# A change to a kernel

A Trainium2 kernel in raw Bass. Each change is traced through the code before it is run; then its result is given, and at the end why.

## The inputs

From the reference program:

~~~python
D_MODEL = 1024
BATCH = 1
SEQ = 512
DEPTH = 1
CHUNK = 64
N_META = 16
EPS = 1e-6
POOL_WIDTH = 512
POOL_GROUPS = 4
POOL_GROUP_DIM = POOL_WIDTH // POOL_GROUPS
POOL_WINDOWS = (2, 4, 8, 16)
GLA_HEADS = 4
GLA_DK = 64
GLA_DV = 128
GLA_KEY = GLA_HEADS * GLA_DK
GLA_VAL = GLA_HEADS * GLA_DV
GLA_GATE_RANK = 16
GLA_TAU = 16.0
D_FF = 4 * D_MODEL
IN_SIZES = (POOL_WIDTH, GLA_KEY, GLA_KEY, GLA_VAL, GLA_VAL, GLA_GATE_RANK, D_MODEL, D_MODEL)
N_IN = sum(IN_SIZES)
IN_SPLITS = [int(s) for s in np.cumsum(IN_SIZES)[:-1]]
MEM_LEN = 256
D_MIX = D_MODEL
D_RWKV = D_MIX // 2
D_CONV = D_MIX - D_RWKV
RWKV_HEAD = 64
RWKV_HEADS = D_RWKV // RWKV_HEAD
CONV_WIDTH = 31
DECAY_LORA = 64
AAA_LORA = 64
MV_LORA = 32
GATE_LORA = 128
XA_HEADS = 4
XA_HEAD_DIM = D_MODEL // XA_HEADS
D_FF_2 = -(-8 * D_MODEL // (3 * 256)) * 256
RMS_EPS = 1e-6
LN_EPS = 1e-5
GN_EPS = 64e-5
DECAY_SCALE = math.exp(-0.5)
N_RWKV_COLS = 3 * D_RWKV + DECAY_LORA + AAA_LORA + GATE_LORA
def setup_inputs(seed=0):
    out = dict(first_inputs(seed))
    for name, value in second_inputs(seed + 1).items():
        if name != "x":
            out[name + "_2"] = value
    return out
def setup_inputs(seed=0):
    import zlib
    import numpy as np
    out = dict(_drawn_inputs(seed))
    spreads = {}
    factors = {'b_gate': 3.307, 'gla_norm': 2.672, 'conv_ln_b_2': 4.667, 'k_k_2': 5.777, 'lnx_b_2': 5.768}
    for name, (base, spread) in spreads.items():
        noise = np.random.default_rng([zlib.crc32(name.encode()), seed]).standard_normal(out[name].shape)
        drawn = base * np.exp(spread * noise) if base else spread * noise
        out[name] = __import__('jax').numpy.asarray(drawn.astype(out[name].dtype))
    for name, factor in factors.items():
        out[name] = (out[name] * factor).astype(out[name].dtype)
    return out
~~~

## The kernel

This version passes the check below. Parts that the changes do not touch are left out, as marked.

~~~python
import concourse.bass as bass
from concourse import mybir
from contextlib import ExitStack
import math
P = 128
UNIT = 2048
DECAY = math.exp(-0.5)
CSH = 26
LAST = {1: 30, 2: 30, 3: 30 - CSH}
PFIRST = 3
LAG = 1
VECS = [("norm_mix", 8), ("pool_scale", 4), ("b_gate", 2), ("gla_norm", 4), ("norm_ffn", 8), ("norm_final", 8),
# ... lines 13 to 39 left out
    def t(tag, w, r0, nk, cols, width=128, kind="T"):
        u.append((tag, w, r0, nk, tuple(cols), width, kind))
    def pair(tag, w, c0, n, nk=8, r0=0):
        for i in range(n):
            t(tag, w, r0, nk, (c0 + 256 * i, c0 + 256 * i + 128))
# ... lines 45 to 66 left out
    for half, tag in enumerate(("wa", "wb")):
# ... lines 68 to 75 left out
        nt = 8 if g < 2 else 6
# ... lines 77 to 82 left out
UNITS = unit_list()
# ... lines 84 to 86 left out
    def up(self, sem, key, by=1):
        self.total[sem] = self.total.get(sem, 0) + by
        self.value[key] = (sem, self.total[sem])
        return self.handle(sem), by
# ... lines 91 to 105 left out
    def wait_ge(self, *keys):
        for key in keys:
            if key is None or self.value is None:
                continue
            sem, n = self.value[key]
            if n > self.seen.get(sem, 0):
                self.seen[sem] = n
                self.raw.wait_ge(self.book.handle(sem), n)
    def up(self, *key):
        stage = key[1] if key[0] == "mm" else key[0]
        return self.book.up(self.letter + "_" + stage.split(".")[0], key)
    def landed(self, sem, *key):
        return self.book.up("d_" + sem, key, 16)
    def mm(self, out_, l, x, start=True, stop=True):
        return self.raw.matmul(out_, l, x, start=start, stop=stop)
    def tr(self, out_, in_, idn):
        return self.raw.transpose(out_, in_, idn)
    def act(self, out_, in_, fn, scale=1.0, bias=0.0):
        return self.raw.activation(out_, in_, fn, bias=bias, scale=scale)
    def cp(self, out_, in_, scale=1.0):
        return self.raw.activation(out_, in_, mybir.ActivationFunctionType.Copy, scale=scale)
    def tt(self, out_, a, b, o):
        return self.raw.tensor_tensor(out_, a, b, o)
# ... lines 129 to 132 left out
    def stt(self, out_, a, s, b, o1, o2):
        return self.raw.scalar_tensor_tensor(out=out_, in0=a, scalar=s, in1=b, op0=o1, op1=o2)
    def dma(self, dst, src):
        return self.raw.dma_start(dst, src)
class Plan:
    def __init__(self):
        self.steps, self.bank, self.before = [], {}, {}
        self.pools = {"D": [0, 1, 2], "M": [3, 4, 5, 6, 7]}
        self.user = {}
        self.done = set()
        self.bgs, self.pace, self.rate, self.weight = [], {}, 1, {}
        self.unit, self.loaded, self.cut = 0, set(), set()
# ... lines 145 to 147 left out
    def put(self, *step):
        self.steps.append(step)
    def take(self, pool, *key):
        b = self.pools[pool].pop(0)
        self.bank[key], self.before[key] = b, self.user.get(b)
        self.user[b] = key
    def rel(self, pool, *key):
        self.pools[pool].append(self.bank[key])
# ... lines 156 to 173 left out
    def load(self, n):
        if n < len(UNITS) and n not in self.loaded:
            self.loaded.add(n)
            self.put("load", n)
    def split(self, n):
        if n < len(UNITS) and n not in self.cut:
            self.cut.add(n)
            self.put("split", n)
    def next_unit(self, tag):
        n = self.unit
        self.unit += 1
        assert UNITS[n][0] == tag, (UNITS[n], tag)
        self.load(n)
        self.load(n + 1)
        self.split(n)
        self.split(n + 1)
        self.load(n + 2)
        return n
    def tile(self, n, j, i, meta=False):
        tag = UNITS[n][0]
        self.take("D", "t." + tag, i)
        if meta:
            self.take("D", "t." + tag + "_m", i)
        self.put("mm", n, j, i, 0)
        self.step(mid=True)
        self.put("mm", n, j, i, 1)
        if meta:
            self.put("mmm", n, j, i)
        self.put("ev." + tag, i)
        self.rel("D", "t." + tag, i)
        if meta:
            self.rel("D", "t." + tag + "_m", i)
        self.step()
# ... lines 207 to 213 left out
    def pair(self, n, i0, meta=False):
        tag = UNITS[n][0]
        for j in range(2):
            self.take("D", "t." + tag, i0 + j)
        for k in range(UNITS[n][3]):
            self.put("ko", n, i0, k)
        if meta:
            for j in range(2):
                self.take("M", "t." + tag + "_m", i0 + j)
                self.put("mmm", n, j, i0 + j)
    def pair_end(self, n, i0, meta=False):
        tag = UNITS[n][0]
        for j in range(2):
            self.put("ev." + tag, i0 + j)
            if meta:
                self.rel("M", "t." + tag + "_m", i0 + j)
            self.rel("D", "t." + tag, i0 + j)
            self.step()
    def cols(self, name, pool="D"):
        self.take(pool, name + ".c")
        self.put("cols", name)
        self.rel(pool, name + ".c")
    def spread(self, name, pool="D"):
        self.take(pool, name + ".s")
        self.put("spread", name)
        self.rel(pool, name + ".s")
def schedule():
    pl = Plan()
    put, mark, has = pl.put, pl.mark, pl.has
# ... lines 243 to 319 left out
    pl.pair(n, 0, meta=True)
# ... lines 321 to 324 left out
    pl.pair_end(n, 0, meta=True)
# ... lines 326 to 333 left out
        pl.tile(n, j, j, meta=True)
    n = pl.next_unit("lr")
    pl.tile(n, 0, 0, meta=True)
# ... lines 337 to 340 left out
    for uu in range(2):
# ... lines 342 to 351 left out
    pl.rate = 2
    for uu in range(2):
# ... lines 354 to 357 left out
        for uu in range(cnt):
# ... lines 359 to 364 left out
    for uu in range(2):
# ... lines 366 to 368 left out
    for uu in range(4):
# ... lines 370 to 374 left out
        for uu in range(4):
# ... lines 376 to 385 left out
        for uu in range(4):
# ... lines 387 to 451 left out
    pl.pace[cv1], pl.pace[cv2] = 4, 3
    pl.weight[cv1], pl.weight[cv2] = 2, 2
    pl.rate = 2
    def lag():
        for _ in range(LAG):
# ... lines 457 to 585 left out
    pl.pace[prep] = 3
    pl.begin(prep, bg_head(0, 0), bg_head(0, 1), bg_head(1, 0), bg_head(1, 1), bg_fin())
    due = None
    for uu in range(1, 7):
# ... lines 590 to 619 left out
    pl.rate = 2
# ... lines 621 to 626 left out
        for uu in range(2):
# ... lines 628 to 646 left out
    pl.pools["M"].append(pl.pools["D"].pop(0))
    pl.begin(bg_out())
# ... lines 649 to 660 stand in the diff
    n = pl.next_unit("wb")
# ... lines 662 to 668 left out
    pl.cols("o2.rs")
    pl.spread("o2.rs")
# ... lines 671 to 677 stand in the diff
        n = pl.next_unit("km")
        for j in range(2):
            pl.tile(n, j, 2 * uu + j)
    for uu in range(4):
# ... lines 682 to 711 left out
    pl.pace[bga] = 3
# ... lines 713 to 721 left out
    pl.rate = 1
    for uu in range(1, 4):
        n = pl.next_unit("wq")
        for j in range(2):
# ... lines 726 to 730 left out
            put("ev.wq", i)
            mark("q", i)
# ... lines 733 to 767 stand in the diff
    f32, f32r, u8 = mybir.dt.float32, mybir.dt.float32r, mybir.dt.uint8
    ALU, ACT = mybir.AluOpType, mybir.ActivationFunctionType
    MUL, ADD, SUB, MAX, MIN, POW = ALU.mult, ALU.add, ALU.subtract, ALU.max, ALU.min, ALU.pow
    pl = schedule()
    ctx = ExitStack()
    with ctx:
# ... lines 774 to 778 left out
        V = sb("vecs_sb", [P, NV + 34])
        C = sb("cf_sb", [P, NCF])
        U = sb("cu_sb", [P, NCU], u8)
        mh = sb("mh", [P, 8, 16])
# ... lines 783 to 811 left out
        def F(s, n=512):
            return ZF[:, s * 512:s * 512 + n]
        def R(s, n=512):
            return ZR[:, s * 512:s * 512 + n]
        def vec(name, i=0):
            c = vcol(name) + i
            return V[:, c:c + 1]
        def mat(name):
            i = MATS.index(name)
            return C[:, i * 128:(i + 1) * 128]
# ... lines 822 to 836 left out
        def c64(x):
# ... lines 838 to 847 stand in the diff
        lrs, vmeta, gup_sb, khm = F(70, 528)[0:16, :], F(33)[0:16, :], F(72)[0:16, 0:256], F(72)[0:16, 256:512]
        ACC, TMP, RSTD, TMP2 = F(66), F(67), F(68), F(69)
# ... lines 850 to 855 left out
        ov = out.rearrange("(k p) t -> p k t", p=P)
        YS = [F(8 + i) for i in range(8)]
# ... lines 858 to 876 left out
        ZC = [ZF[:, 47 * 512 + 542 * i:47 * 512 + 542 * (i + 1)] for i in range(4)]
# ... lines 878 to 884 left out
        AC = [F(48 + i) for i in range(8)]
# ... lines 886 to 892 left out
        def mem_hl(k):
            ks = slice((k % 2) * 256, (k % 2) * 256 + 256)
            return R(32 + k // 2)[:, ks], R([36, 37, 40, 41][k // 2])[:, ks]
        def pr_ap(h, tt):
# ... lines 897 to 904 stand in the diff
            z = hp % 3
# ... lines 906 to 916 left out
        STAT = {
# ... lines 918 to 921 left out
            "mid.b": (ACC, [TMP, TMP2], 512, 128, "ones1024", 28, 0.0, RSTD),
            "conv.n": (F(58), [F(45), F(46)], 512, 128, "ones512", 52, 1e-5, F(51)),
# ... lines 924 to 939 stand in the diff
            return max(1, STAT[s][2] // 128)
        def tn_of(s):
            c = STAT[s][5]
            return tn[0:STAT[s][3], c:c + nt_of(s)]
# ... lines 944 to 950 stand in the diff
        def used(n):
# ... lines 952 to 955 left out
            if tag in ("v", "vm"):
# ... lines 957 to 963 stand in the diff
                return R(34 + k), R(39 + k), ("in.mx", k)
            if tag == "go":
                return R(62 + k), R(29 + k), ("in.os", k)
            if tag == "wo":
                return R(8 + k), R(16 + k), ("in.m", k)
            if tag == "f1":
                return R(24 + k), R(32 + k), ("ffn.u", k)
            if tag == "f2":
                return R(40 + k), R(48 + k), ("ffn.h", i // 8 * 8 + k)
            if tag in ("cv", "p"):
                return R(8 + k), R(16 + k), ("mid.x", k)
            if tag == "wa":
                return (*cat_hl(k), ("cat", k))
            if tag == "wb":
                return R(RO[k]), R(KS[k]), ("fin.out", k)
# ... lines 979 to 989 stand in the diff
        prep_done = lambda hp: [("prep.P", hp), ("prep.t", hp, 2)]
# ... lines 991 to 996 left out
        def run(e, table):
            for what, *a in pl.steps:
# ... lines 999 to 1013 stand in the diff
                tag, nk = UNITS[n][0], UNITS[n][3]
                K = ("t." + tag, i)
                if half == 0:
# ... lines 1017 to 1022 stand in the diff
                for k in range(8):
                    dense(n, j, ps(*K), k, (muh[:, k, :], mul_[:, k, :], ("in.ms", k)), 16, K)
            def kt(n, j, i, k):
# ... lines 1026 to 1029 left out
            def ko(n, i0, k):
# ... lines 1031 to 1036 left out
            def rows(n, i, name):
# ... lines 1038 to 1042 left out
                for k in range(8):
                    rh, rl = WH[n % 2][:, k * 256:k * 256 + 256], WL[n % 2][:, k * 256:k * 256 + 256]
                    if name == "m":
                        xh, xl, key = muh[:, k, :], mul_[:, k, :], ("in.ms", k)
                    else:
                        xh, xl, key = operand(UNITS[n][0], i, k)
                        xh, xl = xh[:, t0:t0 + w], xl[:, t0:t0 + w]
                    e.wait_ge(("w.lo", n, k // 4), key)
                    e.mm(b[0:w, 0:256], xh, rh, start=(k == 0), stop=False)
                    e.mm(b[0:w, 0:256], xh, rl, start=False, stop=False)
# ... lines 1053 to 1063 stand in the diff
                b, o = ps(s + ".s"), tn_of(s)
                e.wait_ge(freed(s + ".s"), (s + ".rt",))
                for i in range(nt_of(s)):
                    t = e.mm(b[:, i * 128:i * 128 + n], o[:, i:i + 1].to_broadcast([n, 128]), ident[0:n, 0:n])
                t.then_inc(*e.up("mm", s + ".s"))
            def gla_gate(i, h):
                n0, n1, _, _ = gate_parts(i, h)
# ... lines 1071 to 1131 left out
                e.mm(ps("in.mx", g)[:, :], pmx[:, g * 128:(g + 1) * 128], F(43 + g)).then_inc(*e.up("mm", "in.mx", g))
# ... lines 1133 to 1141 left out
                e.mm(ps("prep.w", hp)[:, :], wau_sb[0:64, hs], F(36)[0:64, :]).then_inc(*e.up("mm", "prep.w", hp))
                e.wait_ge(freed("prep.a", hp))
                e.mm(ps("prep.a", hp)[:, :], wau_sb[64:128, hs], F(36)[64:128, :]).then_inc(*e.up("mm", "prep.a", hp))
# ... lines 1145 to 1161 left out
                halves(ps("prep.n", hp), TC, blk2).then_inc(*e.up("mm", "prep.n", hp))
            def prep_kn(hp):
                e.wait_ge(freed("prep.kn", hp), ("prep.pw", hp))
                per_head(ps("prep.kn", hp), tn[:, 36:44]).then_inc(*e.up("mm", "prep.kn", hp))
# ... lines 1166 to 1169 left out
                turn(ps("prep.vt", hp), F(VS[hp])).then_inc(*e.up("mm", "prep.vt", hp))
            def prep_turn(hp, c):
                e.wait_ge(freed("prep.t", hp, c), ("prep." + ("nB", "K", "P")[c], hp))
                turn(ps("prep.t", hp, c), (nB, F(KS[hp]), Pp)[c]).then_inc(*e.up("mm", "prep.t", hp, c))
# ... lines 1174 to 1197 left out
                turn8(ps("head.ta", hp, hh), head_bufs(hp, hh)[0]).then_inc(*e.up("mm", "head.ta", hp, hh))
# ... lines 1199 to 1201 left out
                turn8(ps(*K), head_bufs(hp, hh)[2]).then_inc(*e.up("mm", *K))
# ... lines 1203 to 1227 left out
            def fin_y1(hp):
# ... lines 1229 to 1232 left out
                for a, rows_, _, bl in CHUNKS:
                    for hh in range(2):
                        _, _, _, _, _, _, QT, GH = head_bufs(hp, hh)
# ... lines 1236 to 1298 left out
                halves(ps("fin.var", hp), ND, blk2).then_inc(*e.up("mm", "fin.var", hp))
            def fin_rs(hp):
                e.wait_ge(freed("fin.rs", hp), ("fin.pw", hp))
                per_head(ps("fin.rs", hp), tn[:, 44:52]).then_inc(*e.up("mm", "fin.rs", hp))
# ... lines 1303 to 1306 left out
            def att_score(h, tt):
# ... lines 1308 to 1319 left out
            def att_out(g, d):
                b = ps("att.o", g, d)
                e.wait_ge(freed("att.o", g, d), ("att.t", g, 1), ("t.vm", pl.base["vm"][3], 1))
                for mt in range(2):
                    t = e.mm(b[:, :], vm_ap[mt][g][:, d * 128:(d + 1) * 128], F(28 + 2 * (g % 2) + mt),
# ... lines 1325 to 1331 stand in the diff
                "prep.turn": prep_turn, "head.a": head_a, "head.pk": head_pk, "head.rt": head_rt, "head.qt": head_qt,
# ... lines 1333 to 1337 left out
        def scalar(e):
            def squares(s, n, src, scale=1.0):
                acc, tmps = STAT[s][0], STAT[s][1]
                if n - len(tmps) >= 1:
                    e.wait_ge((s + ".acc", n - len(tmps)))
                dst = acc if n == 0 else tmps[n % len(tmps)]
                e.act(dst, src, ACT.Square, scale=scale).then_inc(*e.up(s + ".sq", n))
            def split(n):
                for c, (a, b) in enumerate(cut_list(n)):
                    e.wait_ge(("w.in", n), used(n - 2))
                    e.cp(WH[n % 2][:, a:b], raw[n % 2][:, a:b]).then_inc(*e.up("w.hi", n, c))
# ... lines 1349 to 1351 left out
            def ms(k):
                e.wait_ge(("in.mh",))
                e.cp(muh[:, k, :], mh[:, k, :], scale=vec("norm_mix", k)).then_inc(*e.up("in.msh", k))
            def sq_in(k):
                squares("in.rs", k, F(k))
# ... lines 1357 to 1362 stand in the diff
                n0, n1, xx, _ = gate_parts(i, h)
                e.wait_ge(("mm", "gla.g", i, h), ("in.U",))
                e.act(xx, ps("gla.g", i, h)[:, 0:n1 - n0], ACT.Abs, bias=vec("b_gate", i)).then_inc(*e.up("gla.ab", i, h))
# ... lines 1366 to 1422 left out
            def ev_ga(i):
                T = (TMP, TMP2)[i % 2]
# ... lines 1425 to 1460 left out
            def ev_cv(idx):
                i, j = idx // 2, idx % 2
                if j:
                    T = F(56 + i % 2)
# ... lines 1465 to 1475 left out
            def conv_scale(i):
                T = F(56 + i % 2)
# ... lines 1478 to 1519 left out
            def prep_turn(hp, c):
                nBt, Kt, _, Pt, _ = prep_bufs(hp)
# ... lines 1522 to 1553 left out
            def ev_wb(i):
                e.wait_ge(("t.wb", i))
                squares("o2.rs", i, YS[i])
            def mem_x(k):
# ... lines 1558 to 1570 stand in the diff
                e.raw.activation(pr_ap(h, tt), ps("att.s", h, tt)[:, 0:256], ACT.Exp, bias=sm[:, c:c + 1], scale=1.0,
                                 accum_out=sm[:, c + 1:c + 2]).then_inc(*e.up("att.s", h, tt))
            def att_turn(g, mt):
                e.wait_ge(("mm", "att.t", g, mt), ("mm", "att.o", g - 2, 1) if g >= 2 else None)
                e.cp(F(28 + 2 * (g % 2) + mt), ps("att.t", g, mt)[:, :]).then_inc(*e.up("att.t", g, mt))
            def att_out(g, d):
# ... lines 1577 to 1586 stand in the diff
                if j == 0:
                    e.wait_ge(("t.gu", idx), ("swi.h", q - 2) if q >= 2 else None)
# ... lines 1589 to 1592 left out
            def ev_dn(i):
                q = i % 8
                if i < 8:
                    e.wait_ge(("mm", "t.dn", i), ("mm", "t.xo", 7))
# ... lines 1597 to 1603 stand in the diff
                "gla.turnm": gla_turnm, "gla.state0": gla_state0, "gla.out": gla_out, "gla.sq": gla_sq, "mix": mix,
# ... lines 1605 to 1607 left out
                "prep.decay": prep_decay, "prep.kk": prep_kk, "prep.v": prep_v, "prep.scale": prep_scale, "prep.shift": prep_shift,
# ... lines 1609 to 1615 stand in the diff
                e.wait_ge(of)
                e.tt(dst, src, rb(hi), SUB).then_inc(*e.up(*key))
            def lo_scaled(key, dst, src, s, hi, *of):
                e.wait_ge(of)
                e.stt(dst, src, s, rb(hi), MUL, SUB).then_inc(*e.up(*key))
            def split(n):
                for c, (a, b) in enumerate(cut_list(n)):
                    lo(("w.lo", n, c), WL[n % 2][:, a:b], raw[n % 2][:, a:b], WH[n % 2][:, a:b], "w.hi", n, c)
# ... lines 1624 to 1627 left out
            def cols(s):
                e.wait_ge(("mm", s + ".c"))
                e.ts(tn_of(s), ps(s + ".c")[0:STAT[s][3], 0:nt_of(s)], STAT[s][6], ADD).then_inc(*e.up(s + ".c"))
# ... lines 1631 to 1645 left out
            def ev_v(n, i):
                uu = n - pl.base["v"][0]
# ... lines 1648 to 1879 left out
            def head_a(hp, hh):
                AT, _, Z, _, _, _, _, _ = head_bufs(hp, hh)
# ... lines 1882 to 1898 left out
            def head_z(hp, hh, lv):
                K, Z = ("head.z", hp, hh, lv), head_bufs(hp, hh)[2]
# ... lines 1901 to 1954 left out
            def ev_vm(n, mt):
                uu = n - pl.base["vm"][0]
# ... lines 1957 to 1975 stand in the diff
                nm, ss = sm[:, c:c + 1], sm[:, c + 1:c + 2]
                e.wait_ge(("mm", "att.s", h, tt), ("mm", "att.t", h - 2, 1) if h >= 2 else None)
                e.raw.tensor_reduce(nm, ps("att.s", h, tt)[:, 0:256], mybir.AxisListType.X, MAX,
                                    negate=True).then_inc(*e.up("att.mx", h, tt))
# ... lines 1980 to 1983 left out
            def att_out(g, d):
                hi, low = o_hl(2 * g + d)
                lo(("att.o", g, d), low, ps("att.o", g, d)[:, :], hi, "att.oh", g, d)
# ... lines 1987 to 2005 stand in the diff
                "gla.zero": gla_zero, "gla.decay": gla_decay, "gla.score": gla_score, "gla.ends": gla_ends,
# ... lines 2007 to 2013 left out
# ... lines 2014 to 2024 stand in the diff
            def power(o, key, *of):
                e.wait_ge(of, ("in.cf",))
                e.tt(o, o, minus_half(o.shape[0], o.shape[1]), POW).then_inc(*e.up(key[0], *key[1:]))
            def cols(s):
                if s != "mid.b":
                    power(tn_of(s), (s + ".rt",), s + ".c")
# ... lines 2031 to 2058 left out
            def tap_g(i, tap, t0):
                dst = CP if i else CO[0]
                c = vcol("conv_w_2") + tap * 4 + i
                if tap == t0:
                    src, w_ = ZC[i][:, tap:tap + 512], V[:, c:c + 1]
# ... lines 2064 to 2077 left out
            def ev_wb(i):
# ... lines 2079 to 2093 stand in the diff
                if j == 0:
                    e.wait_ge(("swi.s", q))
                    e.tt(T, T, T2, MUL).then_inc(*e.up("swi.a", q))
                else:
                    e.wait_ge(("t.gu", idx), ("swi.a", q))
                    e.tt(T, T, T2, MUL).then_inc(*e.up("swi.b", q))
                    e.wait_ge(("swi.hh", q), ("swi.b", q))
# ... lines 2101 to 2116 stand in the diff
                sz = unit_size(UNITS[n])
                o = sum(unit_size(u) for u in UNITS[:n]) * P
                if n >= 2:
                    e.wait_ge(("w.lo", n - 2, len(cut_list(n - 2)) - 1))
                e.dma(raw[n % 2][:, 0:sz],
                      wstream[o:o + P * sz].rearrange("(p n) -> p n", n=sz)).then_inc(*e.landed(f"w{n % 2}", "w.in", n))
# ... lines 2123 to 2144 left out
            def x2r():
                e.wait_ge(("mid.x2o", 7), ("fin.out", 3), ("mm", "fin.y", 3))
                for i in range(8):
                    e.dma(F(i), x2v[:, i, :]).then_inc(*e.landed(f"x{i}", "o2.xd", i))
            def mem_in():
# ... lines 2150 to 2162 stand in the diff
        value = book.value
# ... lines 2164 to 2166 left out
        def _(eng):
            sync(Eng(eng, "s", book, value))
        @block.tensor
        def _(eng):
            tensor(Eng(eng, "p", book, value))
        @block.scalar
        def _(eng):
            scalar(Eng(eng, "a", book, value))
        @block.vector
        def _(eng):
            vector(Eng(eng, "v", book, value))
        @block.gpsimd
        def _(eng):
# ... lines 2180 to 2182 left out
    I = {k: np.asarray(v) for k, v in inputs.items()}
    flat = []
    for tag, w, r0, nk, cols, width, kind in unit_list():
# ... lines 2186 to 2205 left out
    M, H = {}, {"le": s % 64 <= t, "lt": s % 64 < t, "eq": s % 64 == t}
# ... lines 2207 to 2249 left out
~~~

## The check

Each version is built for the chip and then run in the instruction-level simulator with its race detector on. The run must end, and the outputs must be finite and agree with the reference within bounds. A version can fail by a data race, a semaphore race, a deadlock, NaN or inf, wrong values, a read of memory that it has not written, or a refusal by the build. The simulator fills memory that was never written with NaN and refuses most reads of bytes that still belong to an earlier tile.

## Change 1, to the kernel above

~~~diff
--- before.py
+++ after.py
@@ -649,12 +649,12 @@
     pl.drain()
     pl.pools["D"].append(pl.pools["M"].pop(0))
     put("x2r")
-    def bg_res(name, mine):
+    def bg_res():
         for i in range(8):
-            put("res.add", name, i)
-            mine or (yield)
-            put("res.split", name, i)
-            mine or (yield)
+            put("res.add", i)
+            yield
+            put("res.split", i)
+            yield
     for j in range(4):
         put("ev.wb", j)
         pl.rel("D" if j < 2 else "M", "t.wb", j)
@@ -671,7 +671,7 @@
     pl.cols("mem.rs")
     pl.spread("mem.rs")
     pl.pair_end(n, 0)
-    bgr = bg_res("o2", False)
+    bgr = bg_res()
     pl.begin(bgr)
     pl.pace[bgr] = 1
     for uu in range(1, 4):
@@ -733,35 +733,100 @@
             pl.rel("D", "t.wq", i)
             pl.step()
     pl.drain()
-    for uu in range(4):
+    pl.pools["D"] += pl.pools["M"]
+    pl.pools["M"] = []
+    for uu in range(2):
         n = pl.next_unit("xo")
         for j in range(2):
             pl.tile(n, j, 2 * uu + j)
-    pl.cols("xo.rs")
-    pl.spread("xo.rs")
-    for _ in bg_res("xo", True):
-        pass
+    def last_units(tag, i0, nk, weave):
+        two = [pl.next_unit(tag), pl.unit]
+        pl.unit += 1
+        stat = {"xo": "xo.rs", "dn": "end.rs"}[tag]
+        for i in range(i0, i0 + 4):
+            pl.take("D", "t." + tag, i)
+        def part(q, h, k0=0, k1=nk):
+            put("mh", two[q // 2], q % 2, i0 + q, h, k0, k1)
+            if k1 == nk:
+                put("evh." + tag, i0 + q, h)
+                if h:
+                    pl.rel("D", "t." + tag, i0 + q)
+        for q in range(4):
+            part(q, 0)
+        part(0, 1, 0, 2)
+        pl.cols(stat + "0")
+        part(0, 1, 2)
+        pl.take("D", stat + "0.s")
+        put("spread", stat + "0")
+        for q in range(4):
+            if q:
+                part(q, 1)
+            weave(q)
+        return two
+    def rows_(name, h, *ks):
+        for k in ks:
+            if k < 8:
+                put(name + ".a", k, h)
+            if k > 0:
+                put(name + ".b", k - 1, h)
+    def weave_xo(q):
+        nx = pl.unit
+        rows_("xr", 0, *[(0, 1), (2,), (3, 4), (5,)][q])
+        if q in (1, 3):
+            pl.load(nx + q // 2)
+            pl.split(nx + q // 2)
+    last_units("xo", 4, 8, weave_xo)
+    gu0 = pl.unit
+    pl.unit += 2
+    pl.load(gu0 + 2)
+    def gu_half(u, h, *ks):
+        for k in ks:
+            put("koh", gu0 + u, 2 * u, k, h)
+    for j in range(2):
+        pl.take("D", "t.gu", j)
+    gu_half(0, 0, 0, 1)
+    pl.cols("xo.rs1")
+    rows_("xr", 0, 6, 7, 8)
+    pl.rel("D", "xo.rs0.s")
+    gu_half(0, 0, 2, 3, 4, 5)
+    pl.take("D", "xo.rs1.s")
+    put("spread", "xo.rs1")
+    gu_half(0, 0, 6, 7)
+    for j in range(2):
+        pl.take("D", "t.gu", 2 + j)
+    rows_("xr", 1, 0, 1, 2)
+    gu_half(1, 0, 0, 1, 2, 3)
+    pl.cols("x4.rs0")
+    rows_("xr", 1, 3, 4, 5, 6, 7, 8)
+    pl.rel("D", "xo.rs1.s")
+    gu_half(1, 0, 4, 5, 6, 7)
+    pl.spread("x4.rs0")
+    gu_half(0, 1, *range(8))
+    pl.split(gu0 + 2)
+    gu_half(1, 1, 0, 1, 2, 3)
+    pl.cols("x4.rs1")
+    gu_half(1, 1, 4, 5, 6, 7)
+    pl.spread("x4.rs1")
+    for i in range(4):
+        put("ev.gu", i)
+        pl.rel("D", "t.gu", i)
+    def weave_end(q):
+        rows_("end", 0, *[(0, 1, 2), (3, 4, 5), (6, 7, 8), ()][q])
     for g in range(3):
         nt = 8 if g < 2 else 6
-        for i in range(nt):
+        for i in range(2 if g == 0 else 0, nt):
             n = pl.next_unit("gu")
-            i0 = 2 * (8 * g + i)
-            if g == 0 and i == 0:
-                pl.pair(n, i0)
-                pl.cols("x4.rs")
-                pl.spread("x4.rs")
-                pl.pair_end(n, i0)
-                continue
             for j in range(2):
-                pl.tile(n, j, i0 + j)
-        for uu in range(4):
+                pl.tile(n, j, 2 * (8 * g + i) + j)
+        for uu in range(4 if g < 2 else 2):
             n = pl.next_unit("dn")
             for j in range(2):
                 pl.tile(n, j, 8 * g + 2 * uu + j)
-    pl.cols("end.rs")
-    pl.spread("end.rs")
-    for i in range(8):
-        put("end", i)
+    last_units("dn", 20, 6, weave_end)
+    pl.cols("end.rs1")
+    pl.take("D", "end.rs1.s")
+    put("spread", "end.rs1")
+    rows_("end", 1, *range(9))
     put("over")
     return pl
 def program(nc, wstream, vecs, cf, cu, xT, metaT, memT, pmix, gup, wau, gupg, out, x2s):
@@ -838,10 +903,14 @@
             return x.rearrange("p (a b) -> p a b", b=64)
         def ps(*key):
             return banks[pl.bank[key]]
+        def half(x, h):
+            return x[:, 256 * h:256 * h + 256]
         def freed(*key):
             k = pl.before[key]
             if k and k[0] in ("fin.y1", "fin.yc"):
                 return k[0:2]
+            if k and k[0] in DIRECT:
+                return DIRECT[k[0]]
             return k
         RS528 = U[:, RS0:RS0 + 528]
         RS512 = U[:, RS0 + 528:NCU]
@@ -897,8 +966,10 @@
             return F(24 + 2 * (h % 2) + tt // 2)[:, (tt % 2) * 256:(tt % 2) * 256 + 256]
         def o_hl(i):
             return R(32 + i), R(40 + i if i < 7 else 63)
-        def res_hl(name, i):
-            return R(16 + i), R([52, 53, 54, 55, 56, 57, 61, 62][i] if name == "o2" else 24 + i)
+        def res_hl(i):
+            return R(16 + i), R([52, 53, 54, 55, 56, 57, 61, 62][i])
+        def xr_hl(i):
+            return R(16 + i), R(24 + i)
         def cat_hl(i):
             return R(CS[i]), R(47 + i)
         def prep_bufs(hp):
@@ -924,16 +995,19 @@
             "o2.rs": (F(63), [F(65), F(67)], 512, 128, "ones1024", 0, 1e-6, RSTD),
             "mem.rs": (F(39)[:, 0:256], [F(39)[:, 256:512]], 256, 128, "ones1024", 8, 1e-6, MR),
             "x3.rs": (F(66), [F(67), F(69)], 512, 128, "ones1024", 4, 1e-6, RSTD),
-            "xo.rs": (F(64), [F(65), F(66)], 512, 128, "ones1024", 12, 1e-6, RSTD),
-            "x4.rs": (F(67), [F(69), F(63)], 512, 128, "ones1024", 16, 1e-6, RSTD),
-            "end.rs": (F(60), [F(61), F(62)], 512, 128, "ones1024", 56, 1e-6, RSTD),
         }
+        for s_, a_, t_, c_ in (("xo.rs", 64, (65, 66), 12), ("x4.rs", 67, (69, 61), 16), ("end.rs", 60, (61, 62), 56)):
+            for h_ in range(2):
+                STAT[s_ + str(h_)] = (half(F(a_), h_), [half(F(x), h_) for x in t_], 256, 128, "ones1024",
+                                      c_ + 2 * h_, 1e-6, half(RSTD, h_))
+        LATE = [s_ + str(h_) for s_ in ("xo.rs", "x4.rs", "end.rs") for h_ in range(2)]
+        DIRECT = {f"{s_}{h_}.s": (key, 7, h_) for s_, key in (("xo.rs", "xr.a"), ("end.rs", "end.a")) for h_ in range(2)}
         for h_ in range(4):
             STAT[f"gla.n{h_}"] = (F(59), [], 512, 128, "ones128", 8 + 4 * h_, 1e-6, F(60))
         BEFORE_SPREAD = {
             "mid.a": [("mm", "t.f2", 31)], "o2.rs": [("p.w", 13), ("mm", "t.wb", 7)], "mem.rs": [("mm", "t.wb", 7)],
-            "x3.rs": [("res.a", "o2", 7)], "xo.rs": [("t.wq", 7)], "x4.rs": [("res.a", "xo", 7)], "ffn.rs": [("t.gb", 7)],
-            "mid.b": [("t.f1", 31)], "end.rs": [("t.gu", 43)], "conv.n": [("conv.j",)],
+            "x3.rs": [("res.a", 7)], "x4.rs0": [("t.wq", 7)], "x4.rs1": [("t.wq", 7)], "ffn.rs": [("t.gb", 7)],
+            "mid.b": [("t.f1", 31)], "conv.n": [("conv.j",)],
             **{f"gla.n{h}": [("gla.y", h - 1)] if h else [] for h in range(4)},
         }
         def nt_of(s):
@@ -944,7 +1018,7 @@
         def acc_end(s):
             if s.startswith("gla.n"):
                 return (s + ".sq", 0)
-            return (s + ".acc", 7 if s != "conv.n" else 3)
+            return (s + ".acc", 3 if s == "conv.n" else 6 if s in LATE else 7)
         def cut_list(n):
             sz = unit_size(UNITS[n])
             return [(0, sz)] if sz <= 1024 else [(0, 1024), (1024, sz)]
@@ -957,7 +1031,7 @@
                 return ("mm", "t." + tag, n, 4 if tag == "v" else 1)
             i = 4 * i + 3 if tag in ("po", "go", "wa", "wb") else 0 if tag == "lr" else 2 * i + 1
             return ("mm", "t." + tag + ("_m" if tag in ("a", "k", "lr") else ""), i)
-        def operand(tag, i, k):
+        def operand(tag, i, k, h=1):
             if tag in ("a", "k", "lr", "q", "v", "r", "ga", "gb"):
                 return R(8 + k), R(16 + k), ("in.x", k)
             if tag == "po":
@@ -979,11 +1053,11 @@
             if tag in ("km", "vm"):
                 return (*mem_hl(k), ("mem.x", k))
             if tag == "wq":
-                return (*res_hl("o2", k), ("res.x", "o2", k))
+                return (*res_hl(k), ("res.x", k))
             if tag == "xo":
                 return (*o_hl(k), ("att.o", k // 2, k % 2))
             if tag == "gu":
-                return (*res_hl("xo", k), ("res.x", "xo", k))
+                return (*xr_hl(k), ("xr.x", k, h))
             return R(32 + k), R(40 + k), ("swi.h", i // 8 * 8 + k)
         def p_key(f):
             return ("p.t12",) if f == 12 else ("p.t13",) if f == 13 else ("p.w", P_ORDER.index(f))
@@ -999,15 +1073,16 @@
                 if what in table:
                     table[what](*a)
         def tensor(e):
-            def dense(n, j, b, k, x, N, done=None):
+            def dense(n, j, b, k, x, N, done=None, c0=0):
                 _, _, _, nk, _, w, _ = UNITS[n]
+                b = b[0:w, c0:c0 + N]
                 c = (j * nk + k) * w
                 lh, ll = WH[n % 2][:, c:c + w], WL[n % 2][:, c:c + w]
                 xh, xl, key = x
                 e.wait_ge(("w.lo", n, min(c // 1024, len(cut_list(n)) - 1)), key)
-                e.mm(b[0:w, 0:N], lh, xh, start=(k == 0), stop=False)
-                e.mm(b[0:w, 0:N], lh, xl, start=False, stop=False)
-                t = e.mm(b[0:w, 0:N], ll, xh, start=False, stop=(k == nk - 1))
+                e.mm(b, lh, xh, start=(k == 0), stop=False)
+                e.mm(b, lh, xl, start=False, stop=False)
+                t = e.mm(b, ll, xh, start=False, stop=(k == nk - 1))
                 if done and k == nk - 1:
                     t.then_inc(*e.up("mm", *done))
             def mm(n, j, i, half):
@@ -1017,6 +1092,19 @@
                     e.wait_ge(freed(*K))
                 for k in range(nk // 2) if half == 0 else range(nk // 2, nk):
                     dense(n, j, ps(*K), k, operand(tag, i, k), 256 if tag == "km" else 512, K)
+            def part(n, j, i, k, h):
+                tag = UNITS[n][0]
+                K = ("t." + tag, i)
+                if k == 0 and h == 0:
+                    e.wait_ge(freed(*K))
+                xh, xl, key = operand(tag, i, k, h)
+                dense(n, j, ps(*K), k, (half(xh, h), half(xl, h), key), 256, K if h else (K[0] + ".0", i), 256 * h)
+            def mh(n, j, i, h, k0, k1):
+                for k in range(k0, k1):
+                    part(n, j, i, k, h)
+            def koh(n, i0, k, h):
+                for j in range(2):
+                    part(n, j, i0 + j, k, h)
             def mmm(n, j, i):
                 K = ("t." + UNITS[n][0] + "_m", i)
                 e.wait_ge(freed(*K))
@@ -1053,11 +1141,16 @@
                     t = e.mm(b[0:w, 0:256], xl, rh, start=False, stop=(k == 7))
                 t.then_inc(*e.up("mm", *K))
             def cols(s):
-                acc, _, _, rows_, m, _, _, _ = STAT[s]
+                acc, tmps, _, rows_, m, _, _, _ = STAT[s]
                 b = ps(s + ".c")
                 e.wait_ge(freed(s + ".c"), acc_end(s), ("in.cf",))
+                if s in LATE:
+                    e.wait_ge((s + ".sq", 7))
                 for i in range(nt_of(s)):
-                    t = e.mm(b[0:rows_, i:i + 1], acc[:, i * 128:i * 128 + rows_], mat(m)[:, 0:1])
+                    c = slice(i * 128, i * 128 + rows_)
+                    t = e.mm(b[0:rows_, i:i + 1], acc[:, c], mat(m)[:, 0:1], stop=s not in LATE)
+                    if s in LATE:
+                        t = e.mm(b[0:rows_, i:i + 1], tmps[7 % len(tmps)][:, c], mat(m)[:, 0:1], start=False)
                 t.then_inc(*e.up("mm", s + ".c"))
             def spread(s):
                 n = STAT[s][3]
@@ -1325,7 +1418,7 @@
                              start=(mt == 0), stop=(mt == 1))
                 t.then_inc(*e.up("mm", "att.o", g, d))
             run(e, {
-                "mm": mm, "mmm": mmm, "kt": kt, "ko": ko, "rows": rows, "cols": cols, "spread": spread, "gla.gate": gla_gate,
+                "mm": mm, "mmm": mmm, "kt": kt, "ko": ko, "mh": mh, "koh": koh, "rows": rows, "cols": cols, "spread": spread, "gla.gate": gla_gate,
                 "gla.score": gla_score, "gla.turn": gla_turn, "gla.turnm": gla_turnm, "gla.state0": gla_state0,
                 "gla.state": gla_state, "gla.out": gla_out, "mix": mix, "conv.mean": conv_mean,
                 "prep.gates": prep_gates, "prep.norm": prep_norm, "prep.kn": prep_kn, "prep.vmm": prep_vmm,
@@ -1357,6 +1450,8 @@
                 squares("in.rm", k, mh[:, k, :])
             def spread(s):
                 acc, _, _, n, _, _, _, dst = STAT[s]
+                if s + ".s" in DIRECT:
+                    return
                 e.wait_ge(("mm", s + ".s"), *BEFORE_SPREAD.get(s, []))
                 e.cp(dst, ps(s + ".s")[:, 0:(nt_of(s) - 1) * 128 + n]).then_inc(*e.up(s + ".s"))
             def gla_gate(i, h):
@@ -1558,13 +1653,16 @@
                 e.wait_ge(("mem.in",))
                 e.cp(mem_hl(k)[0], mem_src(k), scale=vec("mem_norm_g_2", k)).then_inc(*e.up("mem.h", k))
                 squares("mem.rs", k, mem_src(k))
-            def res_add(name, i):
-                e.wait_ge(("res.b", name, i))
-                squares("x3.rs" if name == "o2" else "x4.rs", i, F(i))
-            def res_split(name, i):
-                e.wait_ge(("res.b", name, i), ("mm", "t.wb", 7) if name == "o2" else ("mm", "t.xo", 7))
-                g = 2 if name == "o2" else 4
-                e.cp(res_hl(name, i)[0], F(i), scale=vec("norm_gains_2", 8 * g + i)).then_inc(*e.up("res.h", name, i))
+            def res_add(i):
+                e.wait_ge(("res.b", i))
+                squares("x3.rs", i, F(i))
+            def res_split(i):
+                e.wait_ge(("res.b", i), ("mm", "t.wb", 7))
+                e.cp(res_hl(i)[0], F(i), scale=vec("norm_gains_2", 16 + i)).then_inc(*e.up("res.h", i))
+            def xr_a(k, h):
+                e.wait_ge(("xr.s", k, h), ("mm", "t.xo.0", 7))
+                e.cp(half(xr_hl(k)[0], h), half(F(k), h), scale=vec("norm_gains_2", 32 + k)).then_inc(*e.up("xr.h", k, h))
+                squares(f"x4.rs{h}", k, half(F(k), h))
             def att_score(h, tt):
                 c = 16 * (h % 2) + 4 * tt
                 e.wait_ge(("att.mx", h, tt), ("mm", "t.wb", 7))
@@ -1577,10 +1675,15 @@
                 e.wait_ge(("mm", "att.o", g, d), ("mm", "mem.rs.c"))
                 e.cp(o_hl(2 * g + d)[0], ps("att.o", g, d)[:, :]).then_inc(*e.up("att.oh", g, d))
             def ev_xo(i):
-                e.wait_ge(("mm", "t.xo", i))
+                e.wait_ge(("mm", "t.xo", i), ("mm", "x3.rs.c"))
+                for h in range(2):
+                    squares(f"xo.rs{h}", i, half(ps("t.xo", i), h))
                 e.cp(YS[i], ps("t.xo", i)[:, :]).then_inc(*e.up("t.xo", i))
-                e.wait_ge(("t.xo", i), ("mm", "x3.rs.c"))
-                squares("xo.rs", i, YS[i])
+            def evh_xo(i, h):
+                K = ("t.xo" if h else "t.xo.0", i)
+                e.wait_ge(("mm", *K))
+                squares(f"xo.rs{h}", i, half(ps("t.xo", i), h))
+                e.cp(half(YS[i], h), half(ps("t.xo", i), h)).then_inc(*e.up(*K))
             def ev_gu(idx):
                 q, j = idx // 2, idx % 2
                 T, T2 = F(56 + q % 2), F(58 + q % 2)
@@ -1597,7 +1700,11 @@
                     e.cp(AC[q], ps("t.dn", i)[:, :]).then_inc(*e.up("t.dn", i))
                 if i >= 16:
                     e.wait_ge(("t.dn", i))
-                    squares("end.rs", q, AC[q])
+                    for h in range(2):
+                        squares(f"end.rs{h}", q, half(AC[q], h))
+            def evh_dn(i, h):
+                e.wait_ge(("t.dn" if h else "t.dn.0", i))
+                squares(f"end.rs{h}", i % 8, half(AC[i % 8], h))
             run(e, {
                 "split": split, "xs": xs, "ms": ms, "sq.in": sq_in, "spread": spread, "gla.gate": gla_gate,
                 "gla.log": gla_log, "gla.decay": gla_decay, "gla.ends": gla_ends, "gla.turn": gla_turn,
@@ -1609,7 +1716,7 @@
                 "prep.turn": prep_turn, "head.ta": head_ta, "head.tz": head_tz, "head.px": head_px, "head.gh": head_gh,
                 "fin.yc": fin_yc, "fin.mu": fin_mu, "fin.g": fin_g, "cat": cat, "ev.wa": ev_wa, "ev.wb": ev_wb, "mem.x": mem_x,
                 "res.add": res_add, "res.split": res_split, "att.score": att_score, "att.turn": att_turn,
-                "att.out": att_out, "ev.xo": ev_xo, "ev.gu": ev_gu, "ev.dn": ev_dn,
+                "att.out": att_out, "evh.xo": evh_xo, "xr.a": xr_a, "evh.dn": evh_dn, "ev.xo": ev_xo, "ev.gu": ev_gu, "ev.dn": ev_dn,
             })
         def vector(e):
             def lo(key, dst, src, hi, *of):
@@ -1957,19 +2064,27 @@
                 e.wait_ge(("mm", "t.vm", n, mt), ("mem.rs.rt",))
                 e.ts(vm_ap[mt][uu], ps("t.vm", n, mt)[:, 0:256], tn_of("mem.rs")[:, mt:mt + 1],
                      MUL).then_inc(*e.up("t.vm", n, mt))
-            def res_add(name, i):
-                src, g = ("t.wb", 1) if name == "o2" else ("t.xo", 3)
-                e.wait_ge((name + ".rs.s",), (src, i), (name + ".rs.sq", i))
-                e.stt(YS[i], YS[i], vec("norm_gains_2", 8 * g + i), RSTD, MUL, MUL).then_inc(*e.up("res.a", name, i))
+            def res_add(i):
+                e.wait_ge(("o2.rs.s",), ("t.wb", i), ("o2.rs.sq", i))
+                e.stt(YS[i], YS[i], vec("norm_gains_2", 8 + i), RSTD, MUL, MUL).then_inc(*e.up("res.a", i))
                 if i % 2 == 0:
-                    e.wait_ge(("res.a", name, i), ("o2.xd", i))
-                    e.tt(F(i), F(i), YS[i], ADD).then_inc(*e.up("res.b", name, i))
-            def res_split(name, i):
-                g = 2 if name == "o2" else 4
-                hi, low = res_hl(name, i)
-                lo_scaled(("res.x", name, i), low, F(i), vec("norm_gains_2", 8 * g + i), hi, "res.h", name, i)
+                    e.wait_ge(("res.a", i), ("o2.xd", i))
+                    e.tt(F(i), F(i), YS[i], ADD).then_inc(*e.up("res.b", i))
+            def res_split(i):
+                hi, low = res_hl(i)
+                lo_scaled(("res.x", i), low, F(i), vec("norm_gains_2", 16 + i), hi, "res.h", i)
+            def xr_a(k, h):
+                y = half(YS[k], h)
+                e.wait_ge(("mm", f"xo.rs{h}.s"), ("t.xo" if h or k < 4 else "t.xo.0", k))
+                e.stt(y, y, vec("norm_gains_2", 24 + k), half(ps(f"xo.rs{h}.s"), 0), MUL, MUL).then_inc(*e.up("xr.a", k, h))
+                if k % 2 == 0:
+                    e.wait_ge(("xr.a", k, h), ("o2.xd", k))
+                    e.tt(half(F(k), h), half(F(k), h), y, ADD).then_inc(*e.up("xr.s", k, h))
+            def xr_b(k, h):
+                hi, low = xr_hl(k)
+                lo_scaled(("xr.x", k, h), half(low, h), half(F(k), h), vec("norm_gains_2", 32 + k), half(hi, h), "xr.h", k, h)
             def ev_wq(i):
-                e.wait_ge(("mm", "t.wq", i), ("x3.rs.s",), ("res.b", "o2", i))
+                e.wait_ge(("mm", "t.wq", i), ("x3.rs.s",), ("res.b", i))
                 e.stt(YS[i], ps("t.wq", i)[:, :], 1.0 / 16, RSTD, MUL, MUL).then_inc(*e.up("t.wq", i))
             def att_score(h, tt):
                 c = 16 * (h % 2) + 4 * tt
@@ -1987,19 +2102,25 @@
             def ev_gu(idx):
                 q, j = idx // 2, idx % 2
                 T = F(56 + q % 2) if j == 0 else F(58 + q % 2)
-                e.wait_ge(("mm", "t.gu", idx), ("x4.rs.s",))
+                e.wait_ge(("mm", "t.gu", idx), ("x4.rs0.s",), ("x4.rs1.s",))
                 e.wait_ge(("swi.a", q) if j else ("swi.h", q - 2) if q >= 2 else None)
                 e.tt(T, ps("t.gu", idx)[:, :], RSTD, MUL).then_inc(*e.up("t.gu", idx))
             def ev_dn(i):
                 if i >= 8:
                     e.wait_ge(("mm", "t.dn", i), ("t.dn", i - 8))
                     e.tt(AC[i % 8], AC[i % 8], ps("t.dn", i)[:, :], ADD).then_inc(*e.up("t.dn", i))
-            def end(i):
-                e.wait_ge(("end.rs.s",), ("end.rs.sq", i), ("t.dn", 16 + i))
-                e.stt(AC[i], AC[i], vec("norm_gains_2", 40 + i), RSTD, MUL, MUL).then_inc(*e.up("end.a", i))
+            def evh_dn(i, h):
+                K, y = ("t.dn" if h else "t.dn.0", i), half(AC[i % 8], h)
+                e.wait_ge(("mm", *K), ("t.dn", i - 8))
+                e.tt(y, y, half(ps("t.dn", i), h), ADD).then_inc(*e.up(*K))
+            def end_a(i, h):
+                y = half(AC[i], h)
+                e.wait_ge(("mm", f"end.rs{h}.s"), (f"end.rs{h}.sq", i), ("t.dn" if h or i < 4 else "t.dn.0", 16 + i))
+                e.stt(y, y, vec("norm_gains_2", 40 + i), half(ps(f"end.rs{h}.s"), 0), MUL, MUL).then_inc(*e.up("end.a", i, h))
+            def end_b(i, h):
                 if i % 2 == 0:
-                    e.wait_ge(("end.a", i), ("res.b", "xo", i), ("res.h", "xo", i), ("x4.rs.sq", i))
-                    e.tt(F(i), F(i), AC[i], ADD).then_inc(*e.up("end.b", i))
+                    e.wait_ge(("end.a", i, h), ("xr.s", i, 1), ("xr.h", i, 1), ("x4.rs1.sq", i))
+                    e.tt(half(F(i), h), half(F(i), h), half(AC[i], h), ADD).then_inc(*e.up("end.b", i, h))
             run(e, {
                 "split": split, "xs": xs, "ms": ms, "cols": cols, "ev.a": ev_a, "ev.k": ev_k, "ev.lr": ev_lr,
                 "ev.q": ev_q, "ev.v": ev_v, "cu": cu_, "pool": pool, "gla.gate": gla_gate, "gla.scan": gla_scan,
@@ -2014,11 +2135,12 @@
                 "head.z": head_z, "fin.y1": fin_y1, "fin.m": fin_m, "fin.n": fin_n, "fin.s0": fin_s0, "fin.s": fin_s,
                 "fin.y": fin_y, "fin.var": fin_var, "fin.rs": fin_rs, "fin.g": fin_g, "cat": cat, "ev.wb": ev_wb, "mem.x": mem_x,
                 "ev.km": ev_km, "ev.vm": ev_vm, "res.add": res_add, "res.split": res_split, "ev.wq": ev_wq,
-                "att.score": att_score, "att.out": att_out, "ev.gu": ev_gu, "ev.dn": ev_dn, "end": end,
+                "att.score": att_score, "att.out": att_out, "xr.a": xr_a, "xr.b": xr_b, "ev.gu": ev_gu, "ev.dn": ev_dn,
+                "evh.dn": evh_dn, "end.a": end_a, "end.b": end_b,
             })
         def gpsimd(e):
             def add_squares(s, n):
-                if n:
+                if n and not (n == 7 and s in LATE):
                     acc, tmps = STAT[s][0], STAT[s][1]
                     e.wait_ge((s + ".sq", n), (s + ".acc", n - 1) if n > 1 else (s + ".sq", 0))
                     e.tt(acc, acc, tmps[n % len(tmps)], ADD).then_inc(*e.up(s + ".acc", n))
@@ -2079,15 +2201,21 @@
                 add_squares("o2.rs", i)
             def mem_x(k):
                 add_squares("mem.rs", k)
-            def res_add(name, i):
+            def res_add(i):
                 if i % 2:
-                    e.wait_ge(("res.a", name, i), ("o2.xd", i))
-                    if name == "xo":
-                        e.wait_ge(("res.x", "o2", i))
-                    e.tt(F(i), F(i), YS[i], ADD).then_inc(*e.up("res.b", name, i))
-                add_squares("x3.rs" if name == "o2" else "x4.rs", i)
+                    e.wait_ge(("res.a", i), ("o2.xd", i))
+                    e.tt(F(i), F(i), YS[i], ADD).then_inc(*e.up("res.b", i))
+                add_squares("x3.rs", i)
             def ev_xo(i):
-                add_squares("xo.rs", i)
+                for h in range(2):
+                    add_squares(f"xo.rs{h}", i)
+            def evh_xo(i, h):
+                add_squares(f"xo.rs{h}", i)
+            def xr_a(k, h):
+                if k % 2:
+                    e.wait_ge(("xr.a", k, h), ("res.x", k), ("x3.rs.sq", k))
+                    e.tt(half(F(k), h), half(F(k), h), half(YS[k], h), ADD).then_inc(*e.up("xr.s", k, h))
+                add_squares(f"x4.rs{h}", k)
             def ev_gu(idx):
                 q, j = idx // 2, idx % 2
                 T, T2 = F(56 + q % 2), F(58 + q % 2)
@@ -2101,16 +2229,20 @@
                     e.tt(R(40 + q % 8), T, rb(R(32 + q % 8)), SUB).then_inc(*e.up("swi.h", q))
             def ev_dn(i):
                 if i >= 16:
-                    add_squares("end.rs", i % 8)
-            def end(i):
+                    for h in range(2):
+                        add_squares(f"end.rs{h}", i % 8)
+            def evh_dn(i, h):
+                add_squares(f"end.rs{h}", i % 8)
+            def end_b(i, h):
                 if i % 2:
-                    e.wait_ge(("end.a", i), ("res.h", "xo", i), ("res.x", "xo", i), ("x4.rs.sq", i))
-                    e.tt(F(i), F(i), AC[i], ADD).then_inc(*e.up("end.b", i))
+                    e.wait_ge(("end.a", i, h), ("xr.h", i, 1), ("xr.x", i, 1), ("x4.rs1.sq", i))
+                    e.tt(half(F(i), h), half(F(i), h), half(AC[i], h), ADD).then_inc(*e.up("end.b", i, h))
             run(e, {
                 "cols": cols, "sq.in": sq_in, "gla.decay": gla_decay, "ev.r": ev_r, "ev.ga": ev_ga, "ev.go": ev_go,
                 "ev.wo": ev_wo, "ev.f1": ev_f1, "ev.f2": ev_f2, "midb": midb, "tap.g": tap_g, "conv.sq": conv_sq,
                 "prep.norm": prep_norm, "fin.var": fin_var, "ev.wb": ev_wb, "mem.x": mem_x,
-                "res.add": res_add, "ev.xo": ev_xo, "ev.gu": ev_gu, "ev.dn": ev_dn, "end": end,
+                "res.add": res_add, "ev.xo": ev_xo, "evh.xo": evh_xo, "xr.a": xr_a, "ev.gu": ev_gu, "ev.dn": ev_dn,
+                "evh.dn": evh_dn, "end.b": end_b,
             })
         def sync(e):
             def load(n):
@@ -2150,13 +2282,13 @@
                 e.wait_ge(("fin.out", 3), ("mm", "fin.y", 3))
                 e.dma(mraw.rearrange("p (k t) -> p k t", t=256),
                       memT.rearrange("(k p) t -> p k t", p=P)).then_inc(*e.landed("mem", "mem.in"))
-            def end(i):
-                e.wait_ge(("end.b", i))
-                e.dma(ov[:, i, :], F(i)).then_inc(*e.landed("out", "end.out", i))
+            def end_b(i, h):
+                e.wait_ge(("end.b", i, h))
+                e.dma(half(ov[:, i, :], h), half(F(i), h)).then_inc(*e.landed("out", "end.out", i, h))
             def over():
-                e.wait_ge(("end.out", 7))
+                e.wait_ge(("end.out", 7, 1))
             run(e, {"load": load, "pro": pro, "ev.go": ev_go, "x2": x2, "pset": pset, "x2r": x2r, "mem.in": mem_in,
-                    "end": end, "over": over})
+                    "end.b": end_b, "over": over})
         book = Book(None)
         for letter, engine in (("p", tensor), ("a", scalar), ("v", vector), ("g", gpsimd), ("s", sync)):
             engine(Eng(Dry(), letter, book, None))
~~~

### Trace

**Step 1, the hunks in order.**
- `bg_res` loses `name` and `mine`; the "o2" residual remains, the "xo" one goes.
- The schedule merges M into D. It adds `last_units` (two units, four tiles, column halves), `rows_`, the weaves, and `koh` for the first two gu units.
- `half`, and `freed` with `DIRECT`.
- `res_hl` is reduced; `xr_hl` is R(16+k), R(24+k).
- STAT gets half statistics: xo F64/65/66, x4 F67/69/61, end F60/61/62, tn columns 12–15, 16–19, 56–59.
- `acc_end` is 6 for LATE; `operand` gains `h`; `dense` gains `c0`; `part`, `mh`, `koh` are new.
- `cols` accumulates two matmuls for LATE.
- ACT: `spread` returns for DIRECT; `xr_a`, `evh_xo`, `evh_dn` are new.
- DVE: `xr_a`, `xr_b`, `evh_dn`, `end_a`, `end_b`. Pool: the matching adds. Sync: one output DMA per half.

**Step 2, banks.** After the merge D should hold all eight banks; the left-out schedule lines do not show every release. `last_units` takes four tiles, one `.c` (returned at once) and one `.s`: at most five held. Tiles 4–7 return at their h=1 part. The gu stretch then holds two gu banks with xo.rs0.s and cols, then with xo.rs1.s, later four gu banks plus one or two. The pool does not run dry.

**Step 3, reuse of the direct banks.** With no ACT copy, who frees xo.rs0.s? `freed` returns `("xr.a", 7, 0)`. DVE increments that key on its last read of `half(ps(...),0)`, and `pl.rel` comes after `rows_("xr", 0, 6, 7, 8)`. The key is produced before any taker needs it. The end banks are never reused.

**Step 4, accumulation inside one bank.** `part(q,0)` runs k=0..7 on columns 0:256 with start at k=0 and stop at k=7. Only later does h=1 start on 256:512. That start clears written-bits over the bank, but the Trainium skill's PSUM page states data is kept, and half 0 adds nothing more. For gu, half 0 of both units ends before half 1 of either. Dn has nk=6; k=5 stops. In `cols`, column 0 gets its start and add before column 1 starts. No partial sum is lost.

**Step 5, can PE write half 1 while half 0 is read?** `evh_xo(4,0)` waits `("mm","t.xo.0",4)` and ACT reads columns 0:256. `part` waits only `if k == 0 and h == 0`, so the k=0,1 matmuls of tile 4's half 1 carry no wait on that read. The bytes are disjoint; the bank is the same. The PSUM page says concurrent access by two engines to one bank and quadrant collides even at disjoint columns, and asks for guards by bank.

Do they meet in time? Between the end of tile 4 half 0 and its half 1 stand parts (1,0), (2,0), (3,0): 72 matmuls of 256 columns, about 7.7 µs warm. ACT needs a 256-wide square and a copy, under 1 µs. After `part(0,1,0,2)`, `cols` waits `sq 7`, so reads of tiles 4–6 are ordered before the rest. Tile 7's half copy follows sq 7 at once on ACT, and PE reaches `part(3,1)` three parts later. For dn the DVE read is one 256-wide add against three parts of 18 matmuls. There is no overlap at these rates, but the bank order is not complete by semaphores. This stays an open risk.

**Step 6, statistics.** For xo.rs0, n=0 writes acc, n=1 tmps[1], n=2 tmps[0]; n=3 waits acc 1; n=7 waits acc 5 and writes tmps[1]. Pool skips n=7. `cols` waits acc 6 and `(s + ".sq", 7)` and reads `tmps[7 % 2]` = tmps[1]. The sum covers eight blocks. `nt_of` is 2, so the spread is 256 columns, matching each half.

**Step 7, scratch reuse.** Is F66 free? `ev_xo` waits `("mm","x3.rs.c")` before its first square; that also covers F67 and F69, since x3's acc 7 precedes it. x4 uses F61 in place of F63. R(61) was read by wq, and ACT `xr_a` waits `("mm","t.xo.0",7)`, after wq on PE. R(16+k) and R(24+k) were last read by wq and attention, also earlier on PE. End reuses F61 at n=2, whose `t.dn` wait descends from PE work after x4's cols. Closed.

**Step 8, xr chain.** DVE `xr_a(0,0)` waits xo.rs0.s and `t.xo` 0. Squares now read PSUM, so in-place YS needs no sq wait. `xr_a(4,0)` waits `t.xo.0` 4, which is the half it uses. The operand pair is SBUF YS and one PSUM tensor, which is legal. F(k) even is added on DVE after its own `xr.a`; prior x3 squares are ordered through x3.rs.s in `ev_wq`. Odd k on Pool waits `xr.a`, `res.x`, `x3.rs.sq`. ACT waits `xr.s`; DVE `xr_b` waits `xr.h`.

RSTD halves are written by x4 spreads after `t.wq` 7, its last reader, and `ev_gu` waits both halves.

**Step 9, deadlock and weights.** All engines walk one step list, so a wait closes no cycle if it names an earlier step, or an event of the same step that does not wait for it in turn. The weave emits xr.b 0; 1; 2,3; 4, then 5–7; gu half 0 uses k=0,1, then 2–5, then 6,7, always after. `cols("x4.rs0")` follows xr.a(7,0). `split(gu0)` at q=1 follows tile 5's h=1, the slot's last use; `split(gu0+1)` at q=3 follows tile 7; `split(gu0+2)` follows gu tile 1. `used` depends partly on unseen lines, but its printed formula 2·i+1 gives 5, 7, 1. `next_unit` already loads and splits the second unit. No cycle.

**Step 10, the end.** Dn 16–19 square both halves, 20–23 by `evh_dn`. `end_a` waits sq i and the right `t.dn` key. On DVE `end_b` waits xr.s, xr.h and x4.rs1.sq; on Pool it waits `xr.x` in place of xr.s. For half 0 these are earlier events on the same engines. DMA (7,1) carries the last total of d_out, so it waits for all sixteen.

**Step 11, names.** `def mh` inside `tensor` hides the buffer `mh` there only; the printed tensor lines use `muh`. Left-out tensor lines cannot be checked. Semaphore letters keep each count on one engine.

**Step 12, weighing.** No byte overlap, cycle or unwritten read was found. The riskiest access is ACT reading half 0 of tile 4 against PE's half 1 start. `cols` and its `sq 7` wait order most of these reads, three intervening parts separate the rest in time, and the bytes are disjoint. A detector that demands order per bank would report it as B. The forecast is a pass, with B as the leading alternative.

Verdict before the run: it passes the check (chance of passing: 73 in 100).

### Result

The version failed with a data race.

~~~text
PsumBankConflict: PSUM bank conflict (core 0): PE WRITE(ps7) and the earlier Activation READ(ps7) both use PSUM bank 7, partitions 0-31, and nothing orders them: the earlier instruction is Activation instruction #741 and engine PE is only synchronized with Activation instructions through #739.
Prior Instruction I-11855 : ACT Activation out=[dt.float32@zf8_set+2048:[[8192, 128], [1, 256]]] in=[dt.float32@ps7_set:[[512, 128], [1, 256]], 0, 1, 0] func=ActivationFunctionType.Copy  update:S[a_t]++1
Current Instruction I-8292 :  PE Matmult out=[dt.float32@ps7_set+256:[[512, 128], [1, 256]]] in=[dt.float32r@zr24_set+4352:[[5120, 128], [1, 256]], dt.float32r@wh0_set:[[2048, 128], [1, 128]]] start_tensor_calc=True stop_tensor_calc=False tile_size=(128, 128) tile_position=(0, 0) 
~~~

## Trying a fix

Steps 5 and 12 found this. `ps7` is tile 4's bank: Activation #741 is its half-0 copy to `YS[4]`, and PE, synchronized through #739, starts half 1 at `ps7+256`. A repair can order half 1 behind half 0's reader; the same goes for dn, gu has none.

~~~diff
--- before.py
+++ after.py
@@ -1096,6 +1096,6 @@
                 tag = UNITS[n][0]
                 K = ("t." + tag, i)
-                if k == 0 and h == 0:
-                    e.wait_ge(freed(*K))
+                if k == 0:
+                    e.wait_ge(freed(*K) if h == 0 else (K[0] + ".0", i) if tag in ("xo", "dn") else None)
                 xh, xl, key = operand(tag, i, k, h)
                 dense(n, j, ps(*K), k, (half(xh, h), half(xl, h), key), 256, K if h else (K[0] + ".0", i), 256 * h)
~~~

The copy follows its square on ACT and is the last half-0 read of an xo bank; the DVE add is the only one for dn. Both keys come from steps placed before any half-1 part, so no cycle arises, and later increments of each counter come from the same engine. gu banks are read only after both halves. The remaining risk is a second fault in scratch reuse or left-out lines, hidden so far. Chance of passing: 84 in 100.

The patched version passed the check.

The run confirms that the wait clears the message and that nothing else fails in the simulator; the patched version was not run on a chip. The patch cures the fault: each half-1 start on "xo" and "dn" now follows the half-0 reader. It gives up only overlap inside one bank, and the column halves stay. The "dn" part was not tested alone. No printed line shows another place to mend.

## Why change 1 failed

The rule comes from the message and from the Trainium skill's PSUM page: two engines may not use one bank and quadrant at once, disjoint columns included. Before the change all matmuls of a tile came ahead of its evacuation, and `freed` held back the bank's next writer.

On a chip the page gives an error and wrong reads if the accesses overlap. About 72 matmuls stand between them, so overlap is not certain (not run).

The trace in hindsight. Step 5 found the pair and quoted `if k == 0 and h == 0`, then set it aside as an open risk with "There is no overlap at these rates". It assumed that an estimated gap of about 7.7 µs (nearer 7.9 with the 2.5 ns per matmul) stands in for a semaphore. The check names a race detector, and the page it cited asks for guards by bank. The printed order of `part(0, 1, 0, 2)` before `pl.cols(stat + "0")` showed that no wait on that read came first.

Step 12 then ranked this B below a pass and took disjoint bytes as a reason, although step 5 had noted that they do not help.

Step 5 also left two relatives open. Tile 7's copy follows the `sq 7` that PE waits for, so it is likely unordered before `part(3, 1)`. "dn" tile 20 likely has the tile 4 fault. The wait in the patched version covers both. "dn" tiles 21 to 23 were already ordered, since the ACT square of tile 23 waits `("t.dn.0", 23)` and `cols` waits that square.

To carry over. When a PSUM tile is split into column halves and the first is evacuated before the second is written, check that the first matmul of the second half is ordered after the evacuation of the first by semaphores, directly or through other waits, since the rule goes by bank and quadrant. An estimated time gap closes nothing.
